# A change to a kernel

A Trainium2 kernel in raw Bass. Each change is traced through the code before it is run; then its result is given, and at the end why.

## The inputs

From the reference program:

~~~python
D_MODEL = 1024
BATCH = 1
SEQ = 512
DEPTH = 2
DEC_BATCH = 1
DEC_SEQ = 32
PAST_LEN = 256
CHUNK = 64
Q_BLOCK = 128
HEAD_DIM = 64
N_DIFF_HEADS = D_MODEL // 256
N_SB_HEADS = D_MODEL // 128
N_FOX_HEADS = D_MODEL // HEAD_DIM
DIFF_W = N_DIFF_HEADS * 2 * HEAD_DIM
SB_W = N_SB_HEADS * HEAD_DIM
FOX_W = N_FOX_HEADS * HEAD_DIM
ROPE_DIM = HEAD_DIM // 4
ROPE_THETA = 500000.0
N_EXPERTS = 16
N_GROUPS = 4
EXPERTS_PER_GROUP = N_EXPERTS // N_GROUPS
TOP_K = 2
D_EXPERT = D_MODEL // 2
N_EVEN = (DEPTH + 1) // 2
N_ODD = DEPTH // 2
FORGET_BIAS_INIT = 3.0
EPS = 1e-6
kernel_name = 'hybrid_stream_diff_sb_fox_moe_step'
_drawn_inputs = setup_inputs
def setup_inputs(seed: int = 0) -> dict:
    key = jax.random.key(seed)
    ks = iter(jax.random.split(key, 40))
    def nrm(shape, scale=1.0):
        return jax.random.normal(next(ks), shape, jnp.float32) * scale
    D = D_MODEL
    return {
        'x_prompt': nrm((BATCH, SEQ, D)),
        'x_sample': nrm((DEC_BATCH, DEC_SEQ, D)),
        'c_prompt': nrm((BATCH, D)),
        'c_sample': nrm((DEC_BATCH, D)),
        'cache_diff_k': nrm((N_EVEN, DEC_BATCH, PAST_LEN, N_DIFF_HEADS, 2 * HEAD_DIM)),
        'cache_diff_v': nrm((N_EVEN, DEC_BATCH, PAST_LEN, N_DIFF_HEADS, 2 * HEAD_DIM)),
        'cache_sb_k': nrm((N_EVEN, DEC_BATCH, PAST_LEN, N_SB_HEADS, HEAD_DIM)),
        'cache_sb_v': nrm((N_EVEN, DEC_BATCH, PAST_LEN, N_SB_HEADS, HEAD_DIM)),
        'cache_fox_k': nrm((N_ODD, DEC_BATCH, PAST_LEN, N_FOX_HEADS, HEAD_DIM)),
        'cache_fox_v': nrm((N_ODD, DEC_BATCH, PAST_LEN, N_FOX_HEADS, HEAD_DIM)),
        'cache_fox_logf': jax.nn.log_sigmoid(FORGET_BIAS_INIT + nrm((N_ODD, DEC_BATCH, PAST_LEN, N_FOX_HEADS))),
        'w_ada': nrm((DEPTH, D, 6 * D), 0.5 * D ** -0.5),
        'b_ada': nrm((DEPTH, 6 * D), 0.02),
        'norm_mix': 1.0 + nrm((DEPTH, D), 0.02),
        'norm_ffn': 1.0 + nrm((DEPTH, D), 0.02),
        'w_in_even': nrm((N_EVEN, D, 3 * DIFF_W + 3 * SB_W), D ** -0.5),
        'w_out_even': nrm((N_EVEN, DIFF_W + SB_W, D), (DIFF_W + SB_W) ** -0.5),
        'diff_lq1': nrm((N_EVEN, HEAD_DIM), 0.1),
        'diff_lk1': nrm((N_EVEN, HEAD_DIM), 0.1),
        'diff_lq2': nrm((N_EVEN, HEAD_DIM), 0.1),
        'diff_lk2': nrm((N_EVEN, HEAD_DIM), 0.1),
        'diff_subln': 1.0 + nrm((N_EVEN, 2 * HEAD_DIM), 0.02),
        'w_in_odd': nrm((N_ODD, D, 3 * FOX_W + N_FOX_HEADS), D ** -0.5),
        'b_forget': FORGET_BIAS_INIT + nrm((N_ODD, N_FOX_HEADS), 0.1),
        'w_out_odd': nrm((N_ODD, FOX_W, D), FOX_W ** -0.5),
        'w_router': nrm((D, N_EXPERTS), D ** -0.5),
        'b_router': nrm((N_EXPERTS,), 0.01),
        'w_gate': nrm((DEPTH, N_EXPERTS, D, D_EXPERT), D ** -0.5),
        'w_up': nrm((DEPTH, N_EXPERTS, D, D_EXPERT), D ** -0.5),
        'w_down': nrm((DEPTH, N_EXPERTS, D_EXPERT, D), D_EXPERT ** -0.5),
        'norm_final': 1.0 + nrm((D,), 0.02),
    }
def setup_inputs(seed=0):
    import zlib
    import numpy as np
    out = dict(_drawn_inputs(seed))
    spreads = {}
    factors = {}
    for name, (base, spread) in spreads.items():
        noise = np.random.default_rng([zlib.crc32(name.encode()), seed]).standard_normal(out[name].shape)
        drawn = base * np.exp(spread * noise) if base else spread * noise
        out[name] = __import__('jax').numpy.asarray(drawn.astype(out[name].dtype))
    for name, factor in factors.items():
        out[name] = (out[name] * factor).astype(out[name].dtype)
    return out
~~~

## The kernel

This version passes the check below. Parts that the changes do not touch are left out, as marked.

~~~python
from contextlib import ExitStack
import numpy as np
import concourse.bass as bass
from concourse import mybir
F32 = mybir.dt.float32
F32R = mybir.dt.float32r
BF16 = mybir.dt.bfloat16
I32 = mybir.dt.int32
ALU = mybir.AluOpType
ACT = mybir.ActivationFunctionType
X = mybir.AxisListType.X
P = 128
D = 1024
KD = D // P
SEQ, DEC, PAST = 512, 32, 256
NT = SEQ // P
TILES = NT + 1
TOK = SEQ + DEC
HD = 64
N_DIFF, N_SB, N_FOX = D // 256, D // 128, D // HD
QKV = 3 * D
CB = 512
NE, NG, EPG = 16, 4, 4
DE = D // 2
KE = DE // P
# ... lines 26 to 30 left out
HT_LEN = KD * TOK + P - DEC
def rows(t):
    return P if t < NT else DEC
# ... lines 34 to 37 left out
class Link:
    def __init__(self, eng, sem, base=0):
        self.eng, self.sem, self.base, self.n = eng, sem, base, 0
# ... lines 41 to 43 left out
    def wait(self):
        self.eng.wait_ge(self.sem, self.base + self.n)
# ... lines 46 to 48 left out
def encoder_step(nc, a, out, rope_dram):
    ctx = ExitStack()
    with ctx:
        def sb(name, shape, dt=F32):
            return ctx.enter_context(nc.sbuf_tensor(name, shape, dt))
        def sems(prefix, *names):
            return {n: ctx.enter_context(nc.semaphore(f"{prefix}_{n}")) for n in names}
# ... lines 56 to 61 left out
        def r32(ap):
            return bass.AP(tensor=rounded[ap.tensor.name], offset=ap.offset, ap=ap.ap)
# ... lines 64 to 81 left out
        causal_b = sb("causal_b", [P, P], BF16)
        chunk_b = sb("chunk_b", [P, P], BF16)
# ... lines 84 to 90 stand in the diff
        neg_from = sb("neg_from", [P, P])
        pick = sb("pick", [P, 32])
        ada_row = sb("ada_row", [2, CB])
# ... lines 94 to 99 stand in the diff
        lamv = work[:, 0:4 * HD].rearrange("p (n d) -> p n d", d=HD)
        lam = sb("lam", [P, 8])
# ... lines 102 to 118 left out
        bank = [ctx.enter_context(nc.psum_tensor(f"bank{i}", [P, 512], F32)) for i in range(8)]
# ... lines 120 to 122 left out
        g = sems("g", "settled", "phase", "const", "load_x", "load_small", "load_rest", "load_rope", "pre_w", "setup")
        out_sems = sems("out", "kv0_0", "kv0_1", "kv1_0", "kv1_1", "y")
        phase_no = {"pe": 0, "act": 0, "dve": 0, "pool": 0}
        def phase_end(name, eng):
            phase_no[name] += 1
            eng.drain()
            eng.sem_inc(g["phase"], 1)
            eng.wait_ge(g["phase"], 4 * phase_no[name])
        def settle(eng):
            eng.sem_inc(g["settled"], 1)
# ... lines 133 to 141 left out
        def setup_pool(pool):
            pool.memset(ident[:, :], 0.0)
            pool.memset(ident_b[:, :], 0.0)
            pool.memset(causal_b[:, :], 0.0)
            pool.memset(chunk_b[:, :], 0.0)
# ... lines 147 to 153 stand in the diff
            pool.memset(pick[:, :], 0.0)
            pool.memset(sel_b[:, :], 0.0)
# ... lines 156 to 160 left out
            for m in (ident, ident_b):
                pool.affine_select(out=m[:, :], in_=m[:, :], compare_op=ALU.not_equal, fill=1.0, base=0,
                                   pattern=[[-1, P]], channel_multiplier=1)
# ... lines 164 to 171 stand in the diff
            pool.affine_select(out=neg_from[:, :], in_=neg_from[:, :], compare_op=ALU.is_ge, fill=0.0, base=0,
                               pattern=[[-1, P]], channel_multiplier=1)
            for q in range(4):
                pool.drain()
                pool.affine_select(out=pick[:, 0:2], in_=pick[:, 0:2], compare_op=ALU.not_equal,
                                   fill=1.0, base=-32 * q, pattern=[[-1, 2]], channel_multiplier=1)
            for q in range(3):
                pool.drain()
                pool.affine_select(out=sel_b[:, :], in_=sel_b[:, :], compare_op=ALU.not_equal,
                                   fill=1.0, base=-32 * q, pattern=[[-1, N_FOX]], channel_multiplier=1)
# ... lines 182 to 209 left out
        def rest_sync(sp):
# ... lines 211 to 220 left out
            sp.dma_start(rope[0:DEC, NT, :, :].rearrange("p a b -> p (a b)"),
                         rope_dram[SEQ:TOK, :]).then_inc(g["load_rope"], 16)
            sp.dma_start(logf[:, 4:6, :], a["cache_fox_logf"][0, 0].rearrange("(t p) h -> p t h", p=P)).then_inc(g["load_rope"], 16)
        AD = sems("ada", "w0", "w1", "bias", "mv", "part", "sum", "row", "stored", "mix", "ffn", "out")
# ... lines 225 to 247 left out
        def ada_sum(pe, c, acc, pre=False):
            pe.wait_ge(AD["part"], c + 1)
            nc.tensor.matmul(acc[0:32, :], pick[:, :], ada_part(pre), start=True, stop=True).then_inc(AD["sum"], 1)
        def ada_copy(act, c, acc, pre=False):
# ... lines 252 to 309 left out
        def ada_act(act):
# ... lines 311 to 318 left out
            act.activation(r32(wf[:, 0, :]), wf[:, 1, :], ACT.Copy).then_inc(g["const"], 1)
            phase_end("act", act)
        def ada_dve(dve):
# ... lines 322 to 327 left out
            dve.tensor_tensor(r32(wf[:, 1, :]), wf[:, 1, :], f32(wf[:, 0, :]), ALU.subtract)
# ... lines 329 to 335 stand in the diff
            if name.startswith("norm_mix"):
                return mod1[0:r, 1, grp, :], mod1[0:r, 0, grp, :]
            return bc[0:r, A2, grp, :], bc[0:r, B2, grp, :]
        EV_A, EV_V = (0, 10, 15, 25), (0, 10, 15, 25)
        TILE_ORDER = (NT, 0, 1, 2, 3)
        def row_rstd(act, o, j, summed=None):
            s, t = NORM, TILE_ORDER[j]
            r = rows(t)
            z = rstd[0:r, t:t + 1]
            if summed is not None:
                act.wait_ge(CO["acc"], TILES * summed + j + 1)
            if j >= 1:
                act.wait_ge(s["square"], TILES * o + j)
            act.activation(junk[0:r, :], x[0:r, t, :], ACT.Square, accum_out=ss[0:r, t:t + 1]).then_inc(s["square"], 1)
            act.wait_ge(s["square"], TILES * o + j + 1)
            act.activation(z, ss[0:r, t:t + 1], ACT.Ln, scale=1.0 / D, bias=eps[0:r, :]).then_inc(s["self"], 1)
            act.wait_ge(s["self"], TILES * o + j + 1)
            act.activation(z, z, ACT.Exp, scale=-0.5).then_inc(s["rstd"], 1)
        def row_gains(dve, l):
            s, o = NORM, 2 * l
            dve.wait_ge(AD["mix"], 80 * (l + 1))
            for grp in range(2):
                scale = scale_shift(f"norm_mix{l}", NT * grp)[0]
                dve.scalar_tensor_tensor(out=scale, in0=scale, scalar=1.0, in1=normg[0:(P, DEC)[grp], :],
                                         op0=ALU.add, op1=ALU.mult).then_inc(s["gain"], 1)
            dve.wait_ge(s["gain"], 2 * o + 2)
        def row_scale(dve, l, j):
            s, o, t = NORM, 2 * l, TILE_ORDER[j]
            r = rows(t)
            dve.wait_ge(s["rstd"], TILES * o + j + 1)
            dve.scalar_tensor_tensor(out=h_rows[0:r, t, :], in0=x[0:r, t, :], scalar=rstd[0:r, t:t + 1],
                                     in1=scale_shift(f"norm_mix{l}", t)[0], op0=ALU.mult, op1=ALU.mult).then_inc(s["scaled"], 1)
        def row_shift(dve, l, j):
            s, o, t = NORM, 2 * l, TILE_ORDER[j]
            dve.wait_ge(s["scaled"], TILES * o + j + 1)
            dve.tensor_tensor(h_rows[:, t, :], h_rows[:, t, :], scale_shift(f"norm_mix{l}", t)[1], ALU.add).then_inc(s["shift_v"], 1)
        def row_bank(j, half):
            return bank[2 + (2 * j + half) % 4]
        def row_turned(j, half):
            return row_bank(j, half)[:, :].rearrange("p (k c) -> p k c", k=4)[:, :, 0:rows(TILE_ORDER[j])]
        def row_part(dst, j, half):
            return dst[:, 4 * half:4 * half + 4, cols(TILE_ORDER[j])]
        def row_high(act, l, j):
            s, o = NORM, 2 * l
            for half in range(2):
                act.wait_ge(s["tr"], 10 * o + 2 * j + half + 1)
                act.activation(r32(row_part(hT, j, half)), row_turned(j, half), ACT.Copy).then_inc(s["ev_a"], 1)
        def row_low(dve, l, j):
            s, o = NORM, 2 * l
            for half in range(2):
# ... lines 386 to 395 stand in the diff
                pool.wait_ge(s["scaled"], TILES * o + j + 1)
                pool.tensor_tensor(h_rows[0:r, t, :], h_rows[0:r, t, :], scale_shift(f"norm_mix{l}", t)[1],
                                   ALU.add).then_inc(s["shifted"], 1)
        def row_turn(pe, l, j):
            s, o, t = NORM, 2 * l, TILE_ORDER[j]
            r = rows(t)
            if j % 2 == 0:
                pe.wait_ge(s["shifted"], 3 * o + j // 2 + 1)
            else:
                pe.wait_ge(s["shift_v"], 2 * o + j // 2 + 1)
            if j >= 2:
                row_evicted(pe, l, j - 2)
            for half in range(2):
# ... lines 409 to 411 left out
                last.then_inc(s["tr"], 1)
        def row_evicted(pe, l, j):
            pe.wait_ge(NORM["ev_a"], EV_A[2 * l] + 2 * j + 2)
            pe.wait_ge(NORM["ev_v"], EV_V[2 * l] + 2 * j + 2)
        def lead_pe(pe, l, last_logits=None):
# ... lines 417 to 431 stand in the diff
            t = OUT_TILES[j]
            pe.wait_ge(s["ev_a"], EV_A[o] + j + 1)
            pe.wait_ge(s["ev_v"], EV_V[o] + j + 1)
            acc = bank[6][0:NE, cols(t)] if t < NT else bank[7][0:NE, 0:DEC]
            for k in range(KD):
                last = nc.tensor.matmul(acc, wr[:, k, :], hT[:, k, cols(t)], start=k == 0, stop=k == KD - 1)
            return last
        def split_product(acc, rows_hi, rows_lo, w_hi, w_lo, first, last):
            nc.tensor.matmul(acc, rows_hi, w_hi, start=first, stop=False)
            nc.tensor.matmul(acc, rows_hi, w_lo, start=False, stop=False)
            return nc.tensor.matmul(acc, rows_lo, w_hi, start=False, stop=last)
        def tile_cols(flat, k, t):
            c = TOK * k + P * t
            return r32(flat[:, c:c + P])
        NB, BW = 8, 3 * P
# ... lines 447 to 457 stand in the diff
        mixT = mix_flat[:, 0:KD * TOK].rearrange("p (k c) -> p k c", k=KD)
        def fuse_load(sp, l, b):
# ... lines 460 to 465 stand in the diff
            else:
                w = a["w_in_even"][0][:, 3 * CB * (b // N_DIFF):3 * CB * (b // N_DIFF + 1)].rearrange("(k p) (s c) -> p k s c", p=P, s=3)
                c0 = P * (b % N_DIFF)
            for h in range(2):
                dst = fu_raw[:, 4 * BW * h:4 * BW * (h + 1)].rearrange("p (k s c) -> p k s c", k=4, s=3)
                for k in range(4):
                    sp.dma_start(dst[:, k, :, :], w[:, 4 * h + k, :, c0:c0 + P]).then_inc(FU[f"raw{h}"], 16)
        def fuse_high(act, l, b, q):
# ... lines 474 to 480 stand in the diff
            dve.wait_ge(FU["hi"], 4 * (NB * l + b) + q + 1)
# ... lines 482 to 506 stand in the diff
            if l == 1:
                eng.wait_ge(FX["pv"], TILES * (b - 1))
            elif b - 2 < N_DIFF:
                eng.wait_ge(DF["pv"], TILES * (b - 1))
            else:
                eng.wait_ge(SB["pv"], TILES * (b - 1) - DIFF_UNITS)
# ... lines 513 to 528 stand in the diff
            c = 0
            for src, r in tiles:
# ... lines 531 to 537 left out
        F0 = sems("f0", "past0", "past1", "lam", "rope_self", "roped", "tr", "tr_ev", "o_ev")
        DF = sems("df", "s", "m", "e", "self_v", "w", "pt", "pt_ev", "pv", "sq", "ss", "self_a", "rs", "normed")
        SB = sems("sb", "z", "self_a", "e", "sp", "r", "tri", "w", "pv")
# ... lines 541 to 585 left out
        def even_pool(pool):
            heads = lambda n: a["cache_" + n][0, 0].rearrange("(t p) h d -> p t (h d)", p=P)
            def past(i):
                n, c0 = ("diff" if i < N_DIFF else "sb"), P * (i % N_DIFF)
                if i >= 2:
                    pool.wait_ge(F0["tr"], 3 * (i - 2) + 3)
                    if i - 2 < N_DIFF:
                        pool.wait_ge(DF["pv"], TILES * (i - 1))
                    else:
                        pool.wait_ge(SB["pv"], TILES * (i - 1) - DIFF_UNITS)
# ... lines 596 to 603 stand in the diff
                else:
                    names, d = ("sb_k", "sb_v"), slice(2 * (b - N_DIFF), 2 * (b - N_DIFF) + 2)
                for n, c0 in zip(names, (P, 2 * P)):
                    pool.dma_start(out[n + "_p"][0, 0, :, d, :].rearrange("(t p) h d -> p t (h d)", p=P),
                                 fu_rows[b % 2][:, 0:NT, c0:c0 + P]).then_inc(out_sems[f"kv0_{b % 2}"], 16)
                    pool.dma_start(out[n + "_s"][0, 0, :, d, :].rearrange("p h d -> p (h d)"),
                                 fu_rows[b % 2][0:DEC, NT, c0:c0 + P]).then_inc(out_sems[f"kv0_{b % 2}"], 16)
# ... lines 611 to 623 left out
            pool.wait_ge(NORM["gain"], 2)
# ... lines 625 to 634 left out
        def even_pe(pe):
# ... lines 636 to 640 left out
            def turn_q_k(i):
                if i >= 1:
                    unit_free(TILES * i - 2)
# ... lines 644 to 651 stand in the diff
            def turn_rest(i):
# ... lines 653 to 659 stand in the diff
                new = fu_rows[i % 2]
                transpose_to(bank[7], [(f0_pk[i % 2][:, 0, :], P), (f0_pk[i % 2][:, 1, :], P), (new[0:DEC, NT, P:2 * P], DEC),
                                       (new[0:DEC, NT, 0:P], DEC)], P).then_inc(F0["tr"], 1)
            def first(u):
# ... lines 664 to 666 left out
                elif u >= 2:
# ... lines 668 to 674 left out
            def diff_scores(u):
                i, t = u // TILES, u % TILES
                r, n = rows(t), nkeys(t)
                k0 = 0 if t < NT else SAMPLE
# ... lines 679 to 840 left out
        def even_act(act):
# ... lines 842 to 906 left out
            def q_out(i):
                act.wait_ge(F0["tr"], 3 * i + 1)
                if i >= 1:
                    scores_done(i)
                act.activation(f0_qT[:, 0:SEQ], fx_bank(TILES * i, 0)[:, :], ACT.Copy, scale=HD ** -0.5).then_inc(F0["tr_ev"], 1)
            def late_out(i):
                act.wait_ge(F0["tr"], 3 * i + 3)
# ... lines 914 to 916 left out
            def norm_square(m):
# ... lines 918 to 922 left out
                else:
                    act.wait_ge(F0["o_ev"], 2 * N_DIFF)
                    act.activation(df_sq_s.rearrange("p (h c) -> p h c", c=DEC), mixT[:, 0:N_DIFF, SEQ:TOK], ACT.Square).then_inc(DF["sq"], 1)
# ... lines 926 to 934 left out
                fuse_high(act, 0, 0, q)
# ... lines 936 to 952 stand in the diff
                if t < NT:
                    if i + 2 < NB:
# ... lines 955 to 959 left out
                    elif t == 3:
                        ada_copy(act, ada_chunk(i, 1), bank[7])
                    elif t == 0 and i == NB - 1:
# ... lines 963 to 979 left out
        def even_dve(dve):
# ... lines 981 to 1010 left out
            def rope_rows(b, t0, nt, r):
                n = nt * 32
                v = fu_rows[b % 2][0:r, t0:t0 + nt, 0:2 * P].rearrange("p t (h d) -> p t h d", d=HD)
# ... lines 1014 to 1021 left out
                dve.tensor_tensor(x1, t1, t2, ALU.subtract)
# ... lines 1023 to 1033 stand in the diff
                if i >= 1:
                    if i - 1 < N_DIFF:
                        dve.wait_ge(DF["s"], 2 * TILES * i)
                    else:
                        dve.wait_ge(SB["z"], 2 * TILES * (i - N_DIFF))
                dve.tensor_copy(f0_kT[:, 0:SEQ], fx_bank(TILES * i, 1)[:, :]).then_inc(F0["tr_ev"], 1)
            def mixed(i, late):
# ... lines 1041 to 1045 left out
                if late:
                    dve.tensor_copy(mixT[:, i, SEQ:TOK], bank[6][:, 0:DEC]).then_inc(F0["o_ev"], 1)
                else:
                    dve.tensor_copy(mixT[:, i, 0:SEQ], bank[6][:, :]).then_inc(F0["o_ev"], 1)
            def norm_apply(m):
# ... lines 1051 to 1053 left out
                else:
                    o, z = mixT[:, 0:N_DIFF, SEQ:TOK], df_sq_s.rearrange("p (h c) -> p h c", c=DEC)
# ... lines 1056 to 1062 left out
            row_gains(dve, 0)
            row_scale(dve, 0, 0)
# ... lines 1065 to 1070 stand in the diff
            row_low(dve, 0, 1)
            row_scale(dve, 0, 4)
            row_low(dve, 0, 2)
            row_low(dve, 0, 3)
            fuse_rows_dve(dve, 0, 1)
# ... lines 1076 to 1079 left out
            fuse_rows_dve(dve, 0, 3)
# ... lines 1081 to 1119 left out
        FG = sems("fg", "pe", "act", "dve", "self_a")
# ... lines 1121 to 1123 left out
        FX = sems("fx", "past0", "past1", "tr", "tr_ev", "s", "m", "e", "p", "pt", "pt_ev", "pv", "o_ev", "self_v")
# ... lines 1125 to 1136 left out
        def fox_sync(sp):
            ck = a["cache_fox_k"][0, 0].rearrange("(t p) h d -> p t (h d)", p=P)
            cv = a["cache_fox_v"][0, 0].rearrange("(t p) h d -> p t (h d)", p=P)
            def past(i):
                if i >= 2:
                    sp.wait_ge(FX["tr"], 3 * (i - 2) + 3)
                    sp.wait_ge(FX["pv"], TILES * (i - 1))
# ... lines 1144 to 1151 stand in the diff
                                 fu_rows[b % 2][:, 0:NT, c0:c0 + P]).then_inc(out_sems[f"kv1_{b % 2}"], 16)
                    sp.dma_start(out[n + "_s"][0, 0, :, d, :].rearrange("p h d -> p (h d)"),
                                 fu_rows[b % 2][0:DEC, NT, c0:c0 + P]).then_inc(out_sems[f"kv1_{b % 2}"], 16)
            fuse_load(sp, 1, 1)
            sp.wait_ge(NORM["shifted"], 9)
            sp.wait_ge(NORM["shift_v"], 6)
            past(0)
            past(1)
            sp.wait_ge(FG["act"], FG_ACT["rows"])
# ... lines 1161 to 1177 left out
        def fox_pool(pool):
            row_pool(pool, 1)
            pool.wait_ge(CO["acc"], TILES)
            pool.memset(d3_b[:, :], 0.0).then_inc(g["const"], 1)
# ... lines 1182 to 1187 stand in the diff
                        r_hi, r_lo = r32(hT[:, k, c0:c1]), r32(hT2[:, k, c0:c1])
                        last = split_product(acc[:, 0:c1 - c0], w_hi, w_lo, r_hi, r_lo, k == 0, k == KD - 1)
# ... lines 1190 to 1192 left out
            def gate_rows():
                pe.wait_ge(FG["dve"], FG_DVE["logf"])
                for t in range(TILES):
                    last = nc.tensor.transpose(bank[4][0:rows(t), N_FOX * t:N_FOX * t + N_FOX], fg_logf[:, cols(t)],
                                               ident[0:N_FOX, 0:N_FOX])
                last.then_inc(FG["pe"], 1)
# ... lines 1199 to 1211 stand in the diff
                new = fu_rows[i % 2]
                transpose_to(bank[7], [(fx_pk[i % 2][:, 0, :], P), (fx_pk[i % 2][:, 1, :], P), (new[0:DEC, NT, P:2 * P], DEC),
                                       (new[0:DEC, NT, 0:P], DEC)], P).then_inc(FX["tr"], 1)
            def scores(u):
                i, t = u // TILES, u % TILES
                r, n = rows(t), nkeys(t)
                if t == 0:
                    pe.wait_ge(FX["tr_ev"], 3 * i + 3)
                elif u >= 2:
                    pe.wait_ge(FX["pt_ev"], 2 * (u - 2) + 2)
                k0 = 0 if t < NT else SAMPLE
# ... lines 1223 to 1272 left out
            pe.wait_ge(FG["act"], FG_ACT["rows"])
# ... lines 1274 to 1303 left out
        def fox_act(act):
# ... lines 1305 to 1314 left out
            def turned(u):
# ... lines 1316 to 1319 left out
                for h in range(2):
                    act.wait_ge(FX["pt"], 2 * u + h + 1)
                    if t < NT:
                        act.activation(fx_pt[h][:, 0:r * n], fx_bank(u, h)[:, 0:r * n], ACT.Copy).then_inc(FX["pt_ev"], 1)
                    else:
                        act.activation(fx_pt[h][:, 0:2 * r], fx_bank(u, h)[:, 0:2 * r], ACT.Copy)
                        act.activation(fx_pt[h][0:DEC, 2 * r:3 * r], fx_bank(u, h)[0:DEC, 2 * r:3 * r],
                                       ACT.Copy).then_inc(FX["pt_ev"], 1)
            def q_out(i):
                act.wait_ge(FX["tr"], 3 * i + 1)
                if i >= 2:
                    act.wait_ge(FX["s"], 2 * TILES * (i - 1))
                act.activation(fx_qT[i % 2][:, 0:SEQ], fx_bank(TILES * i, 0)[:, :], ACT.Copy, scale=HD ** -0.5).then_inc(FX["tr_ev"], 1)
            def late_out(i):
                act.wait_ge(FX["tr"], 3 * i + 3)
# ... lines 1335 to 1344 left out
            row_high(act, 1, 1)
# ... lines 1346 to 1351 stand in the diff
            fuse_rows_act(act, 1, 2)
# ... lines 1353 to 1355 left out
            act.wait_ge(FG["dve"], FG_DVE["biased"])
# ... lines 1357 to 1363 stand in the diff
            late_out(0)
            act.wait_ge(FG["dve"], FG_DVE["rest"])
            act.activation(d3_b[64:64 + N_FOX, :], fg_res, ACT.Copy).then_inc(FG["act"], 1)
            act.wait_ge(FG["pe"], FG_PE["turned"])
            act.activation(logf[:, 0:NT, :], bank[4][:, 0:NT * N_FOX].rearrange("p (t h) -> p t h", h=N_FOX), ACT.Copy)
# ... lines 1369 to 1374 stand in the diff
                if t < NT:
# ... lines 1376 to 1391 left out
        def fox_dve(dve):
# ... lines 1393 to 1409 left out
            def k_out(i):
                dve.wait_ge(FX["tr"], 3 * i + 2)
                if i >= 2:
                    dve.wait_ge(FX["s"], 2 * TILES * (i - 1))
                dve.tensor_copy(fx_kT[i % 2][:, 0:SEQ], fx_bank(TILES * i, 1)[:, :]).then_inc(FX["tr_ev"], 1)
            def mixed(i, late):
                dve.wait_ge(FX["pv"], TILES * i + (TILES if late else NT))
                if late:
                    dve.tensor_copy(mixT[:, i, SEQ:TOK], bank[6][:, 0:DEC]).then_inc(FX["o_ev"], 1)
# ... lines 1419 to 1425 left out
            row_scale(dve, 1, 0)
# ... lines 1427 to 1432 stand in the diff
            row_low(dve, 1, 1)
# ... lines 1434 to 1438 left out
            row_low(dve, 1, 3)
            fuse_rows_dve(dve, 1, 1)
# ... lines 1441 to 1447 stand in the diff
            dve.tensor_scalar(fg_y[:, 0:SEQ], bank[7][0:N_FOX, :], bf_t[:, :], None, ALU.add)
            lk.do(dve.tensor_scalar(fg_y[:, SEQ:TOK], bank[6][0:N_FOX, 0:DEC], bf_t[:, :], None, ALU.add))
            dve.wait_ge(FG["pe"], FG_PE["past"])
# ... lines 1451 to 1457 stand in the diff
            lk.do(dve.tensor_copy(fg_late[:, PAST:PAST + DEC], fg_logf[:, SEQ:TOK]))
            dve.tensor_tensor_scan(fg_cum[:, 0:SEQ], ones[0:N_FOX, 0:1].to_broadcast([N_FOX, SEQ]), fg_logf[:, 0:SEQ], 0.0,
                                   ALU.mult, ALU.subtract)
            lk.do(dve.tensor_tensor_scan(fg_cum[:, SEQ:SEQ + PAST + DEC], ones[0:N_FOX, 0:1].to_broadcast([N_FOX, PAST + DEC]),
# ... lines 1462 to 1465 left out
            dve.tensor_copy(d2_b[0:N_FOX, :], fg_res).then_inc(FG["dve"], 1)
# ... lines 1467 to 1472 stand in the diff
                fuse_rows_dve(dve, 1, u + TILES)
# ... lines 1474 to 1494 left out
        OUT = sems("outp", "w0", "w1", "hi", "lo", "mm", "ev", "add")
# ... lines 1496 to 1499 left out
        def out_quarter(i):
            q = i % 4
            if 4 <= i < 8:
                c0, c1 = 2 * TOK * q + (P - DEC if q else 0), min(2 * TOK * (q + 1) + P - DEC, KD * TOK)
                return hT2_flat[:, c0:c1], hT_flat[:, c0:c1], mix_flat[:, c0:c1]
# ... lines 1505 to 1511 stand in the diff
        def out_high(act, l, i):
            hi, low, whole = out_quarter(i)
            if not 4 <= i < 8:
                act.wait_ge(OUT[f"w{i // 8}"], 16 * l + 16)
            act.activation(r32(hi), whole, ACT.Copy).then_inc(OUT["hi"], 1)
        def out_low(dve, l, i):
            hi, low, whole = out_quarter(i)
            dve.wait_ge(OUT["hi"], 12 * l + i + 1)
            dve.tensor_tensor(r32(low), whole, f32(hi), ALU.subtract).then_inc(OUT["lo"], 1)
        def kv_stored(eng, l):
            for n in range(2):
                eng.wait_ge(out_sems[f"kv{l}_{n}"], 16 * 2 * NB)
        def out_pe(pe, l):
            s, o = NORM, 2 * l + 1
            name = f"norm_ffn{l}"
            def product(j, n):
                t = OUT_TILES[j]
                hi, lo = (r32(v.rearrange("p (k c) -> p k c", k=KD)) for v in (out_hi[n], ring[:, 1 - n, :]))
                if j >= 2:
                    pe.wait_ge(OUT["ev"], 10 * l + 2 * (j - 2) + n + 1)
                for k in range(KD):
                    if j == 0 and k % 2 == 0:
                        pe.wait_ge(OUT["lo"], 12 * l + (4, 8)[n] + k // 2 + 1)
                    last = split_product(bank[2 * (j % 2) + n][:, :], tile_cols(hT2_flat, k, t), tile_cols(hT_flat, k, t),
                                         hi[:, k, :], lo[:, k, :], k == 0, k == KD - 1)
                last.then_inc(OUT["mm"], 1)
            def turn(j):
                t = OUT_TILES[j]
                r = rows(t)
                if j in OUT_POOL:
                    pe.wait_ge(s["shifted"], 3 * o + j + 1)
                else:
                    pe.wait_ge(s["shift_v"], 2 * o + j - 2)
                if j >= 1:
                    pe.wait_ge(s["ev_a"], EV_A[o] + j)
                    pe.wait_ge(s["ev_v"], EV_V[o] + j)
                for half in range(2):
# ... lines 1549 to 1551 left out
                    last.then_inc(s["tr"], 1)
# ... lines 1553 to 1564 left out
        def out_act(act, l):
# ... lines 1566 to 1572 left out
            def evacuate(j):
                act.wait_ge(s["tr"], 10 * o + 2 * j + 1)
                act.activation(hT[:, 0:4, cols(OUT_TILES[j])], turned(j, 0), ACT.Copy).then_inc(s["ev_a"], 1)
            for j, t in enumerate(OUT_TILES):
# ... lines 1577 to 1579 left out
                act.activation(junk[0:r, :], x[0:r, t, :], ACT.Square, accum_out=ss[0:r, t:t + 1]).then_inc(s["square"], 1)
# ... lines 1581 to 1605 left out
                dve.tensor_copy(hT[:, 4:8, cols(OUT_TILES[j])], turned(j, 1)).then_inc(s["ev_v"], 1)
# ... lines 1607 to 1621 left out
                    dve.tensor_tensor(h_rows[0:r, t, :], h_rows[0:r, t, :], scale_shift(name, t)[1], ALU.add).then_inc(s["shift_v"], 1)
# ... lines 1623 to 1630 left out
                pool.tensor_tensor(h_rows[0:r, t, :], h_rows[0:r, t, :], scale_shift(f"norm_ffn{l}", t)[1], ALU.add).then_inc(s["shifted"], 1)
# ... lines 1632 to 1906 left out
        def moe_pe(pe, l):
# ... lines 1908 to 1922 left out
            def gate_or_up(c, n):
# ... lines 1924 to 1929 left out
                acc = bank[2 if c == "g" else 3][:, :]
                hi, lo = (r32(v[c].rearrange("p (k c) -> p k c", k=KD)) for v in (m_high, m_low))
# ... lines 1932 to 1944 left out
            def down_before(n, last_down=False):
                pe.wait_ge(s["al"], n)
                hi, lo = (r32(v[slab_of("d", last_down)].rearrange("p (k c) -> p k c", k=KE)) for v in (m_high, m_low))
# ... lines 1948 to 2122 left out
            dve.tensor_tensor(x[0:r, t, :], x[0:r, t, :], y0, ALU.add).then_inc(s["acc"], 1)
# ... lines 2124 to 2228 left out
    half = HD // 4 // 2
# ... lines 2230 to 2250 left out
~~~

## The check

Each version is built for the chip and then run in the instruction-level simulator with its race detector on. The run must end, and the outputs must be finite and agree with the reference within bounds. A version can fail by a data race, a semaphore race, a deadlock, NaN or inf, wrong values, a read of memory that it has not written, or a refusal by the build. The simulator fills memory that was never written with NaN and refuses most reads of bytes that still belong to an earlier tile. The race detector takes semaphore waits and drains, with what follows from them, as order. Queue order serves between TensorE's matmuls and transposes, except in the row-tile case below; on another engine it does not order a compute instruction's write after an earlier compute instruction's read, whatever the distance. It also counts as data races, when nothing orders them, two engines on one PSUM bank and 32-partition quadrant, reads included; two matmuls from different row tiles of one tiling mode into one bank and quadrant; and two Pool instructions in which different Q7 cores both read or both write the same 16 partitions, the cores being counted from each operand's start partition. A wait on an engine's compute instruction covers its earlier compute instructions. Most reads of SBUF or PSUM bytes last written under another tensor's name are refused, padding included.

## Change 1, to the kernel above

~~~diff
--- before.py
+++ after.py
@@ -84,7 +84,6 @@
         strict_b = sb("strict_b", [P, P], BF16)
         ones = sb("ones", [P, P])
         neg_ones = sb("neg_ones", [P, P])
-        upto = sb("upto", [P, P])
         before_b = sb("before_b", [P, P], BF16)
         ones_b = sb("ones_b", [P, P], BF16)
         mask_b = sb("mask_b", [P, TILES * NE], BF16)
@@ -94,6 +93,7 @@
         eps = sb("eps", [P, 1])
         silu_c = sb("silu_c", [P, KD, 32])
         c_in = sb("c_in", [P, 2, KD])
+        sample_T = sb("sample_T", [P, KD, DEC])
         ss = sb("ss", [P, 8])
         rstd = sb("rstd", [P, 8])
         rope = sb("rope", [P, TILES, 2, 8])
@@ -147,7 +147,6 @@
             pool.memset(strict_b[:, :], 0.0)
             pool.memset(ones[:, :], 1.0)
             pool.memset(neg_ones[:, :], -1.0)
-            pool.memset(upto[:, :], 1.0)
             pool.memset(before_b[:, :], 1.0)
             pool.memset(ones_b[:, :], 1.0)
             pool.memset(neg_from[:, :], -1.0)
@@ -164,8 +163,6 @@
             pool.affine_select(out=causal_b[:, :], in_=causal_b[:, :], compare_op=ALU.is_ge, fill=NEG, base=0,
                                pattern=[[-1, P]], channel_multiplier=1)
             pool.affine_select(out=strict_b[:, :], in_=strict_b[:, :], compare_op=ALU.is_ge, fill=NEG, base=-1,
-                               pattern=[[1, P]], channel_multiplier=-1)
-            pool.affine_select(out=upto[:, :], in_=upto[:, :], compare_op=ALU.is_ge, fill=0.0, base=0,
                                pattern=[[1, P]], channel_multiplier=-1)
             pool.affine_select(out=before_b[:, :], in_=before_b[:, :], compare_op=ALU.is_ge, fill=0.0, base=-1,
                                pattern=[[1, P]], channel_multiplier=-1)
@@ -329,7 +326,7 @@
             phase_end("dve", dve)
         h_rows = arena[:, 0:TILES * D].rearrange("p (t d) -> p t d", d=D)
         junk = arena[:, 14336:15360]
-        NORM = sems("norm", "square", "rstd", "scaled", "shifted", "tr", "ev_a", "ev_v", "self", "gain", "shift_v", "pad")
+        NORM = sems("norm", "square", "rstd", "scaled", "shifted", "tr", "ev_a", "ev_v", "self", "gain", "shift_v", "smp")
         NORM_NO = {"norm_mix0": 0, "norm_ffn0": 1, "norm_mix1": 2, "norm_ffn1": 3}
         def scale_shift(name, t):
             r, grp = rows(t), group(t)
@@ -386,10 +383,15 @@
                 dve.wait_ge(s["ev_a"], EV_A[o] + 2 * j + half + 1)
                 dve.tensor_tensor(r32(row_part(hT2, j, half)), row_turned(j, half), f32(row_part(hT, j, half)),
                                   ALU.subtract).then_inc(s["ev_v"], 1)
+        def row_sample(dve, l):
+            s, o = NORM, 2 * l
+            for half in range(2):
+                dve.wait_ge(s["tr"], 10 * o + half + 1)
+                dve.tensor_copy(sample_T[:, 4 * half:4 * half + 4, :], row_turned(0, half)).then_inc(s["smp"], 1)
         def row_pool(pool, l):
             s, o = NORM, 2 * l
             for flat in (hT_flat, hT2_flat):
-                pool.tensor_copy(r32(flat[:, KD * TOK:HT_LEN]), ones[:, 0:P - DEC]).then_inc(s["pad"], 1)
+                pool.tensor_copy(r32(flat[:, KD * TOK:HT_LEN]), ones[:, 0:P - DEC])
             for j in (0, 2, 4):
                 t = TILE_ORDER[j]
                 r = rows(t)
@@ -417,15 +419,16 @@
             row_turn(pe, l, 0)
             row_turn(pe, l, 1)
             row_turn(pe, l, 2)
-            for t in range(TILES):
-                row_evicted(pe, l, min(t + 1, TILES - 1))
-                if t == NT:
-                    pe.wait_ge(NORM["pad"], 2 * l + 2)
-                    if last_logits:
-                        last_logits()
+            pe.wait_ge(NORM["smp"], 2 * l + 2)
+            fuse_sample(pe, l, 0, bank[6], 0, KD)
+            for t in range(NT):
+                row_evicted(pe, l, t + 1)
+                if t == NT - 1 and last_logits:
+                    last_logits()
                 fuse_product(pe, l, t, 0, KD)
                 if t + 3 < TILES:
                     row_turn(pe, l, t + 3)
+            fuse_product(pe, l, NT, 0, KD)
         RT = sems("rt", "logits", "e", "turned", "self", "mask", "pos", "cnt", "rows", "near", "far", "map", "slots", "h")
         def router_logits(pe, name, j):
             s, o = NORM, NORM_NO[name]
@@ -447,11 +450,12 @@
         UNITS = NB * TILES
         DIFF_UNITS = N_DIFF * TILES
         SAMPLE = SEQ
-        FU = sems("fu", "raw0", "raw1", "hi", "lo", "mm", "ev_a", "ev_v")
+        FU = sems("fu", "raw0", "raw1", "hi", "lo", "mm", "smp", "ev_a", "ev_v", "ev_s")
         ring_flat = ring[:, :, :].rearrange("p a b -> p (a b)")
         fu_raw = bc_flat[:, 0:KD * BW]
         fu_hi = [ring_flat[:, 2 * KD * BW * i:2 * KD * BW * i + KD * BW] for i in range(2)]
         fu_lo = [ring_flat[:, 2 * KD * BW * i + KD * BW:2 * KD * BW * (i + 1)] for i in range(2)]
+        SW = BW // 4
         by_row = lambda v: v.rearrange("p (k c) -> p k c", k=KD)
         fu_rows = [arena[:, TILES * BW * i:TILES * BW * (i + 1)].rearrange("p (t c) -> p t c", c=BW) for i in range(2)]
         mix_flat = arena[:, 10624:10624 + HT_LEN]
@@ -460,6 +464,7 @@
             g_b = NB * l + b
             if b >= 1:
                 sp.wait_ge(FU["lo"], 4 * g_b)
+                sp.wait_ge(FU["smp"], g_b)
             if l == 1:
                 w = a["w_in_odd"][0][:, 0:QKV].rearrange("(k p) (s c) -> p k s c", p=P, s=3)
                 c0 = P * b
@@ -474,7 +479,7 @@
             g_b = NB * l + b
             act.wait_ge(FU[f"raw{q // 2}"], 64 * g_b + 64)
             if b >= 2:
-                act.wait_ge(FU["mm"], TILES * (g_b - 1))
+                act.wait_ge(FU["mm"], NT * (g_b - 1))
             c = slice(2 * BW * q, 2 * BW * (q + 1))
             act.activation(r32(fu_hi[b % 2][:, c]), fu_raw[:, c], ACT.Copy).then_inc(FU["hi"], 1)
         def fuse_low(dve, l, b, q):
@@ -482,25 +487,51 @@
             c = slice(2 * BW * q, 2 * BW * (q + 1))
             dve.tensor_tensor(r32(fu_lo[b % 2][:, c]), fu_raw[:, c], f32(fu_hi[b % 2][:, c]), ALU.subtract).then_inc(FU["lo"], 1)
         def fuse_product(pe, l, n, k0, k1):
-            if n >= NB * TILES:
+            b, t = n // TILES, n % TILES
+            if b + t // NT >= NB:
                 return
-            b, t = n // TILES, n % TILES
+            if k0 == 0 and n >= 2:
+                fuse_rows_out(pe, l, n - 2)
+            if t == NT:
+                fuse_sample(pe, l, b + 1, bank[n % 2], k0, k1)
+                return
             hi, lo = r32(by_row(fu_hi[b % 2])), r32(by_row(fu_lo[b % 2]))
             for k in range(k0, k1):
                 if t == 0 and k % 2 == 0:
                     pe.wait_ge(FU["lo"], 4 * (NB * l + b) + k // 2 + 1)
-                if k == 0 and n >= 2:
-                    fuse_rows_out(pe, l, n - 2)
                 last = split_product(bank[n % 2][:, 0:BW], tile_cols(hT_flat, k, t), tile_cols(hT2_flat, k, t),
                                      hi[:, k, :], lo[:, k, :], k == 0, k == KD - 1)
             if k1 == KD:
                 last.then_inc(FU["mm"], 1)
+        def fuse_sample(pe, l, b, acc, k0, k1):
+            w = by_row(fu_raw)
+            for k in range(k0, k1):
+                if k % 4 == 0:
+                    pe.wait_ge(FU[f"raw{k // 4}"], 64 * (NB * l + b) + 64)
+                for q in range(4):
+                    last = nc.tensor.matmul(acc[DEC * q:DEC * (q + 1), 0:SW], sample_T[:, k, :], w[:, k, SW * q:SW * (q + 1)],
+                                            start=k == 0, stop=k == KD - 1)
+            if k1 == KD:
+                last.then_inc(FU["smp"], 1)
         def fuse_rows_out(eng, l, n):
             g_b, t = NB * l + n // TILES, n % TILES
-            if t % 2 == 0:
-                eng.wait_ge(FU["ev_a"], 3 * g_b + t // 2 + 1)
+            if t == NT:
+                sample_rows_out(eng, g_b + 1)
+            elif t % 2 == 0:
+                eng.wait_ge(FU["ev_a"], 2 * g_b + t // 2 + 1)
             else:
                 eng.wait_ge(FU["ev_v"], 2 * g_b + t // 2 + 1)
+        def prompt_rows_out(eng, g_b):
+            eng.wait_ge(FU["ev_a"], 2 * g_b + 2)
+            eng.wait_ge(FU["ev_v"], 2 * g_b + 2)
+        def sample_rows_out(eng, g_b):
+            eng.wait_ge(FU["ev_s"], 4 * (g_b + 1))
+        def sample_rows(act, l, b, acc):
+            act.wait_ge(FU["smp"], NB * l + b + 1)
+            fuse_rows_free(act, l, b)
+            for q in range(4):
+                act.activation(fu_rows[b % 2][0:DEC, NT, SW * q:SW * (q + 1)], acc[DEC * q:DEC * (q + 1), 0:SW],
+                               ACT.Copy).then_inc(FU["ev_s"], 1)
         def fuse_rows_free(eng, l, b):
             if b < 2:
                 return
@@ -513,16 +544,18 @@
             eng.wait_ge(out_sems[f"kv{l}_{b % 2}"], 16 * 4 * (b // 2))
         def fuse_rows_act(act, l, n):
             b, t = n // TILES, n % TILES
-            if n < NB * TILES and t % 2 == 0:
-                act.wait_ge(FU["mm"], UNITS * l + n + 1)
+            if n < NB * TILES and t in (0, 2):
+                act.wait_ge(FU["mm"], NT * (NB * l + b) + t + 1)
                 fuse_rows_free(act, l, b)
-                act.activation(fu_rows[b % 2][0:rows(t), t, :], bank[n % 2][0:rows(t), 0:BW], ACT.Copy).then_inc(FU["ev_a"], 1)
+                act.activation(fu_rows[b % 2][:, t, :], bank[n % 2][:, 0:BW], ACT.Copy).then_inc(FU["ev_a"], 1)
         def fuse_rows_dve(dve, l, n):
             b, t = n // TILES, n % TILES
-            if n < NB * TILES and t % 2 == 1:
-                dve.wait_ge(FU["mm"], UNITS * l + n + 1)
+            if n < NB * TILES and t in (1, 3):
+                dve.wait_ge(FU["mm"], NT * (NB * l + b) + t + 1)
                 fuse_rows_free(dve, l, b)
-                dve.tensor_copy(fu_rows[b % 2][0:rows(t), t, :], bank[n % 2][0:rows(t), 0:BW]).then_inc(FU["ev_v"], 1)
+                dve.tensor_copy(fu_rows[b % 2][:, t, :], bank[n % 2][:, 0:BW]).then_inc(FU["ev_v"], 1)
+        def sample_bank(b):
+            return bank[6] if b == 0 else bank[(TILES * b - 1) % 2]
         def fx_bank(u, h):
             return bank[2 + 2 * (u % 2) + h]
         def transpose_to(out_bank, tiles, np_):
@@ -596,8 +629,8 @@
                 pool.dma_start(f0_pk[i % 2], heads(n + "_k")[:, :, c0:c0 + P]).then_inc(F0[f"past{i % 2}"], 16)
                 pool.dma_start(f0_pv[i % 2], heads(n + "_v")[:, :, c0:c0 + P]).then_inc(F0[f"past{i % 2}"], 16)
             def store(b):
-                pool.wait_ge(FU["ev_a"], 3 * b + 3)
-                pool.wait_ge(FU["ev_v"], 2 * b + 2)
+                prompt_rows_out(pool, b)
+                sample_rows_out(pool, b)
                 if b < N_DIFF:
                     pool.wait_ge(F0["roped"], 2 * b + 2)
                     names, d = ("diff_k", "diff_v"), slice(b, b + 1)
@@ -644,8 +677,7 @@
                 if i < N_DIFF:
                     pe.wait_ge(F0["roped"], 2 * i + 1)
                 else:
-                    pe.wait_ge(FU["ev_a"], 3 * i + 2)
-                    pe.wait_ge(FU["ev_v"], 2 * i + 2)
+                    prompt_rows_out(pe, i)
                 for n in range(2):
                     transpose_to(fx_bank(TILES * i, n), [(fu_rows[i % 2][:, t, P * n:P * n + P], P) for t in range(NT)],
                                  P).then_inc(F0["tr"], 1)
@@ -653,7 +685,7 @@
                 if i < N_DIFF:
                     pe.wait_ge(F0["roped"], 2 * i + 2)
                 else:
-                    pe.wait_ge(FU["ev_a"], 3 * i + 3)
+                    sample_rows_out(pe, i)
                 pe.wait_ge(F0[f"past{i % 2}"], 32 * (i // 2) + 32)
                 if i >= 1:
                     pe.wait_ge(AD["row"], ada_chunk(i - 1, 1) + 1)
@@ -936,17 +968,20 @@
             row_high(act, 0, 0)
             row_high(act, 0, 1)
             row_high(act, 0, 2)
+            sample_rows(act, 0, 0, sample_bank(0))
             fuse_rows_act(act, 0, 0)
             row_high(act, 0, 3)
             row_high(act, 0, 4)
             fuse_rows_act(act, 0, 2)
             for q in range(4):
                 fuse_high(act, 0, 1, q)
-            fuse_rows_act(act, 0, 4)
+            sample_rows(act, 0, 1, sample_bank(1))
             q_out(0)
             late_out(0)
             for u in range(UNITS):
                 i, t = u // TILES, u % TILES
+                if t == 0 and 1 <= i < NB - 1:
+                    sample_rows(act, 0, i + 1, sample_bank(i + 1))
                 fuse_rows_act(act, 0, u + TILES)
                 if t == 0:
                     first(u)
@@ -1023,11 +1058,10 @@
                 dve.tensor_tensor(x2, t3, t4, ALU.add).then_inc(F0["roped"], 1)
                 dve.wait_ge(F0["roped"], 2 * b + 1 + (t0 == NT))
             def rope_prompt(b):
-                dve.wait_ge(FU["ev_a"], 3 * b + 2)
-                dve.wait_ge(FU["ev_v"], 2 * b + 2)
+                prompt_rows_out(dve, b)
                 rope_rows(b, 0, NT, P)
             def rope_sample(b):
-                dve.wait_ge(FU["ev_a"], 3 * b + 3)
+                sample_rows_out(dve, b)
                 rope_rows(b, NT, 1, DEC)
             def k_out(i):
                 dve.wait_ge(F0["tr"], 3 * i + 2)
@@ -1065,6 +1099,7 @@
             row_scale(dve, 0, 1)
             row_shift(dve, 0, 1)
             row_scale(dve, 0, 2)
+            row_sample(dve, 0)
             row_low(dve, 0, 0)
             row_scale(dve, 0, 3)
             row_shift(dve, 0, 3)
@@ -1144,8 +1179,8 @@
                 sp.dma_start(fx_pk[i % 2], ck[:, :, P * i:P * i + P]).then_inc(FX[f"past{i % 2}"], 16)
                 sp.dma_start(fx_pv[i % 2], cv[:, :, P * i:P * i + P]).then_inc(FX[f"past{i % 2}"], 16)
             def store(b):
-                sp.wait_ge(FU["ev_a"], 3 * (NB + b) + 3)
-                sp.wait_ge(FU["ev_v"], 2 * (NB + b) + 2)
+                prompt_rows_out(sp, NB + b)
+                sample_rows_out(sp, NB + b)
                 for n, c0 in (("fox_k", P), ("fox_v", 2 * P)):
                     d = slice(2 * b, 2 * b + 2)
                     sp.dma_start(out[n + "_p"][0, 0, :, d, :].rearrange("(t p) h d -> p t (h d)", p=P),
@@ -1182,6 +1217,7 @@
             phase_end("pool", pool)
         def fox_pe(pe):
             def gate_logits():
+                sample_rows_out(pe, NB)
                 for k in range(KD):
                     w_hi, w_lo = (r32(wf[:, i, N_FOX * k:N_FOX * k + P]) for i in range(2))
                     for acc, c0, c1 in ((bank[7], 0, SEQ), (bank[6], SEQ, TOK)):
@@ -1199,13 +1235,12 @@
             def turn_q_k(i):
                 if i >= 1:
                     pe.wait_ge(FX["pt_ev"], 2 * (TILES * i - 2) + 2)
-                pe.wait_ge(FU["ev_a"], 3 * (NB + i) + 2)
-                pe.wait_ge(FU["ev_v"], 2 * (NB + i) + 2)
+                prompt_rows_out(pe, NB + i)
                 for n in range(2):
                     transpose_to(fx_bank(TILES * i, n), [(fu_rows[i % 2][:, t, P * n:P * n + P], P) for t in range(NT)],
                                  P).then_inc(FX["tr"], 1)
             def turn_rest(i):
-                pe.wait_ge(FU["ev_a"], 3 * (NB + i) + 3)
+                sample_rows_out(pe, NB + i)
                 pe.wait_ge(FX[f"past{i % 2}"], 32 * (i // 2) + 32)
                 if i >= 1:
                     pe.wait_ge(AD["row"], i + 16)
@@ -1346,6 +1381,7 @@
             row_rstd(act, 2, 3, 0)
             row_high(act, 1, 2)
             row_rstd(act, 2, 4, 0)
+            sample_rows(act, 1, 0, sample_bank(0))
             fuse_rows_act(act, 1, 0)
             row_high(act, 1, 3)
             row_high(act, 1, 4)
@@ -1357,7 +1393,7 @@
             lk.do(act.activation(fg_e, fg_y, ACT.Abs))
             lk.do(act.activation(fg_e, fg_e, ACT.Exp, scale=-1.0))
             act.activation(fg_e, fg_e, ACT.Ln, bias=1.0).then_inc(FG["act"], 1)
-            fuse_rows_act(act, 1, 4)
+            sample_rows(act, 1, 1, sample_bank(1))
             q_out(0)
             act.wait_ge(FG["dve"], FG_DVE["second"])
             act.activation(d3_b[32:32 + N_FOX, :], d2_b[0:N_FOX, :], ACT.Copy).then_inc(FG["act"], 1)
@@ -1369,6 +1405,8 @@
             act.activation(logf[0:DEC, 6, :], bank[4][0:DEC, NT * N_FOX:TILES * N_FOX], ACT.Copy).then_inc(FG["act"], 1)
             for u in range(UNITS):
                 i, t = u // TILES, u % TILES
+                if t == 0 and 1 <= i < NB - 1:
+                    sample_rows(act, 1, i + 1, sample_bank(i + 1))
                 fuse_rows_act(act, 1, u + TILES)
                 if t == 0:
                     probs(u)
@@ -1427,6 +1465,7 @@
             combine(dve, 0, 2)
             row_scale(dve, 1, 1)
             row_shift(dve, 1, 1)
+            row_sample(dve, 1)
             row_low(dve, 1, 0)
             combine(dve, 0, 3)
             row_scale(dve, 1, 2)
@@ -1441,7 +1480,6 @@
             row_low(dve, 1, 4)
             fuse_low(dve, 1, 1, 0)
             fuse_low(dve, 1, 1, 1)
-            fuse_rows_dve(dve, 1, 3)
             lk = Link(dve, FX["self_v"])
             dve.wait_ge(FG["pe"], FG_PE["logits"])
             dve.wait_ge(g["load_rest"], 64)
@@ -1451,7 +1489,7 @@
             dve.tensor_copy(fg_late[:, 0:PAST], bank[5][0:N_FOX, 0:PAST]).then_inc(FG["dve"], 1)
             fuse_low(dve, 1, 1, 2)
             fuse_low(dve, 1, 1, 3)
-            k_out(0)
+            fuse_rows_dve(dve, 1, 3)
             dve.wait_ge(FG["act"], FG_ACT["log"])
             dve.scalar_tensor_tensor(out=fg_logf, in0=fg_y, scalar=0.0, in1=fg_e, op0=ALU.min, op1=ALU.subtract).then_inc(FG["dve"], 1)
             dve.wait_ge(FG["dve"], FG_DVE["logf"])
@@ -1467,6 +1505,7 @@
             dve.wait_ge(FG["dve"], FG_DVE["second"])
             dve.tensor_tensor(fg_res, fg_res, d2_b[0:N_FOX, :], ALU.subtract).then_inc(FG["dve"], 1)
             dve.drain().then_inc(FG["dve"], 1)
+            k_out(0)
             maxima(0)
             for u in range(UNITS):
                 i, t = u // TILES, u % TILES
@@ -1505,7 +1544,7 @@
             n, c = (0 if i < 4 else 1), slice(2 * CB * q, 2 * CB * (q + 1))
             return out_hi[n][:, c], ring[:, 1 - n, c], ring[:, 1 - n, c]
         def out_load_block(sp, l, n):
-            sp.wait_ge(FU["mm"], UNITS * (l + 1))
+            sp.wait_ge(FU["mm"], NT * NB * (l + 1))
             sp.dma_start(ring[:, 1 - n, :].rearrange("p (k c) -> p k c", k=KD),
                          a["w_out_even" if l == 0 else "w_out_odd"][0][:, CB * n:CB * n + CB].rearrange("(k p) c -> p k c", p=P)
                          ).then_inc(OUT[f"w{n}"], 16)
~~~

### Trace

1. The hunks, in order.
- `upto` allocation, memset and `affine_select` removed.
- New SBUF tensor `sample_T` [P, KD, DEC], fp32.
- NORM semaphore "pad" becomes "smp".
- New `row_sample` on VectorE: copies `row_turned(0, half)` into `sample_T`. `row_pool` loses its pad increment.
- `lead_pe`: waits on smp, runs `fuse_sample` into bank[6], loops over NT tiles, then `fuse_product(pe, l, NT, ...)`. The pad wait is gone.
- FU gains "smp" and "ev_s"; SW = 384 // 4 = 96.
- `fuse_load` waits on FU smp; `fuse_high` counts mm by NT.
- `fuse_product` sends t == NT to `fuse_sample` for block b + 1; new `fuse_sample`, `sample_rows`, `prompt_rows_out`, `sample_rows_out`.
- `fuse_rows_act` handles t in (0, 2), `fuse_rows_dve` t in (1, 3); new `sample_bank`.
- Stores, turns and rope switch to the new wait helpers.
- `even_act` and `fox_act` call `sample_rows`; `even_dve` and `fox_dve` call `row_sample` before `row_low(…, 0)`.
- `gate_logits` waits `sample_rows_out(pe, NB)`.
- `fox_dve` moves `fuse_rows_dve(dve, 1, 3)` and `k_out(0)` later.
- `out_load_block` waits for mm at NT * NB * (l + 1).

2. What `row_sample` reads. TILE_ORDER[0] = NT, so j = 0 is the sample tile, 32 rows. `row_bank(0, half) = bank[2 + half]`: bank[2] and bank[3]. `row_turned` views the bank as [128, 4, 128] and cuts it to [128, 4, 32], on all 128 partitions, so all four quadrants. The destination slice `sample_T[:, 4*half:4*half+4, :]` is [128, 4, 32]; shapes agree. The wait `s["tr"] >= 10*o + half + 1` gives 1 and 2 for l = 0, and 21 and 22 for l = 1. `row_turn(pe, l, 0)` increments tr once per half, so TensorE's write is ordered before the copy.

3. Who else reads bank[2] and bank[3] in that window? `row_high(act, l, 0)`: `act.wait_ge(s["tr"], 10 * o + 2 * j + half + 1)`, which is 1 and 2 for l = 0, then `act.activation(r32(row_part(hT, 0, half)), row_turned(0, half), ACT.Copy)`. These are the same banks, the same partitions and the same wait values as in step 2.

4. Is the VectorE read ordered after the ScalarE read? In the passing code the VectorE reader of these banks is `row_low`, which waits `s["ev_a"] >= EV_A[o] + 2*j + half + 1`, the completion of ScalarE's read. `row_sample` has no such wait and stands before `row_low(dve, 0, 0)`. The earlier printed waits on VectorE in `even_dve` are:
- `row_gains`: AD mix and gain.
- `row_scale(0, 0..2)`: `s["rstd"]` at 1, 2, 3.
- `row_shift(0, 1)`: its own `scaled`.

Only the rstd waits refer to ScalarE. They cover `row_high(act, 0, 0)` only if ScalarE runs `row_rstd` for j = 2 after it. The printed order in `even_act` is `fuse_high(act, 0, 0, q)` at line 935, then `row_high` 0, 1, 2 with no `row_rstd` between or after them up to `q_out(0)`. Lines 926 to 934 are left out; the printed sequence holds no rstd increment after `row_high(act, 0, 0)`. An rstd increment after `late_out(0)` cannot be the one meant, since `q_out(0)` depends on tiles that `row_scale(0, 2)` feeds. So rstd = 3 precedes `row_high(act, 0, 0)` and says nothing of it.

5. Is the ScalarE read ordered after the VectorE read instead? `row_high(act, 0, 0)` waits on tr only. tr = 1 follows from `row_turn(pe, 0, 0)`, whose printed wait is `shifted >= 1` from Pool, which follows `scaled >= 1`; that is VectorE's `row_scale(0, 0)`, earlier than `row_sample`. The `fuse_high` calls before it wait on `FU["raw…"]` at 64, a DMA. NORM smp is waited on by TensorE alone, after `row_turn` 0, 1 and 2. No chain leads from `row_sample` to `row_high(act, 0, 0)`. Two engines therefore read bank[2], then bank[3], in every quadrant with no order. The Trainium skill, page "PSUM — Partial Sum Buffer", states that a ScalarE read with a VectorE read on one bank and quadrant raises the collision error, and the check counts that pair as a data race. This is a fault in layer 0, at the first normalised tile.

6. Overwrite of banks 2 and 3. `row_turn(pe, l, 2)` reuses bank[2 + 4 % 4] = bank[2] and bank[3], after `row_evicted(pe, l, 0)`: ev_v >= 2 for l = 0. That count comes from `row_low(dve, 0, 0)`, which follows `row_sample` on VectorE, and a wait on an engine's compute instruction covers its earlier compute instructions. This closes.

7. Legality of `fuse_sample`. The stationary operand `sample_T[:, k, :]` is [128, 32] fp32, the moving one is [128, 96] fp32 from `fu_raw`, the output is partitions 32q to 32q + 32 by 96 columns. The Trainium skill, page "TensorE: Matmul & The Clock Gate", puts column tiles at PSUM partitions 32j to 32j + 32 with positions 0/32/64/96, which q = 0..3 matches. All four share the row tile. Each group's `start=k == 0` clears bits only in its own quadrant, so the four interleaved groups stay independent. That page also notes an unsupported quadrant 3 in its XBUS description; whether the builder refuses partition 96 cannot be read from the printed lines. `sample_rows` reads partitions 32q onward and writes partitions 0 to 31 on ScalarE; a single-input copy, with 4 × 96 = 384 columns covered.

8. Counts. mm rises 4 per block: `fuse_rows_act` for b = 1, t = 2 waits 4 + 3 = 7; the last total is 32 per layer, matching `out_load_block`. smp rises once for block 0, then at n = 4, 9, …, 34 for blocks 1 to 7; n = 39 has b + 1 = 8 and returns. That is 8 per layer, matching `NB*l + b + 1`. ev_s rises 4 per block on one engine. `fuse_load` for b = 1 waits smp >= 1 before overwriting `fu_raw`, which closes TensorE's read; raw waits at 64 per block cover four DMAs of 16 each.

9. Banks 0 and 1. n = 4 writes bank[0] after `fuse_rows_out(2)`, ev_a >= 2. `sample_bank(1) = bank[4 % 2]` = bank[0] agrees, and `sample_bank(7) = bank[34 % 2]` = bank[0] agrees with n = 34. n = 6 waits ev_s >= 8, the evacuation of block 1's sample rows. In `even_act`, `sample_rows(0, 1)` follows `fuse_high(0, 1, q)` and needs only raw of block 1; no cycle appears in the printed lines.

10. Bank 6 in layer 1. `gate_logits` writes it after ev_s >= 36, which `sample_rows(act, 1, 0)` supplies before `row_high(act, 1, 3)`. TensorE calls it at t = 3, after smp = 9 was raised, so the wait can be met.

11. The removed pad wait. `tile_cols(hT_flat, k, t)` now runs with t <= 3, ending at 544·7 + 512 = 4320 < 4352, short of the pad. `out_pe` still reads the pad, after phase barriers with drains. Any remaining use of `upto` would lie in lines left out.

12. Weighing. Counts and bank reuse close in steps 6 to 11. A refusal over the column tile at partition 96 is possible but not shown. The unordered pair of step 5, ScalarE's `row_high(act, 0, 0)` and VectorE's `row_sample(dve, 0)` on bank[2], lacks an ordering on every schedule and comes first in the run. The forecast is a data race, a PSUM bank conflict.

Verdict before the run: it fails with a data race (chance of passing: 7 in 100).

### Result

The version failed with a data race.

~~~text
PsumBankConflict: PSUM bank conflict (core 0): Activation READ(bank2) and the earlier DVE READ(bank2) both use PSUM bank 2, partitions 0-31, and nothing orders them: the earlier instruction is DVE instruction #24 and engine Activation is only synchronized with DVE instructions through #20.
Prior Instruction I-9252 : DVE TensorCopy wait:S[norm_tr]>=1 out=[dt.float32@sample_T_set:[[256, 128], [1, 128]]] in=[dt.float32@bank2_set:[[512, 128], [128, 4], [1, 32]]]  update:S[norm_smp]++1
Current Instruction I-6935 : ACT Activation wait:S[norm_tr]>=1 out=[dt.float32r@hT_r_49_set+512:[[4448, 128], [544, 4], [1, 32]]] in=[dt.float32@bank2_set:[[512, 128], [128, 4], [1, 32]], 0, 1, 0] func=ActivationFunctionType.Copy  update:S[norm_ev_a]++1
~~~

## Trying a fix

Steps 3 to 5 found this fault. The DVE TensorCopy (#24, `norm_tr` >= 1, output `sample_T`) is `row_sample` at half 0; the Activation, also waiting only `norm_tr` >= 1, is `row_high(act, 0, 0)`. DVE waits for `ev_a` instead, as `row_low` does, in both layers and halves.

~~~diff
--- before.py
+++ after.py
@@ -387,5 +387,5 @@
             s, o = NORM, 2 * l
             for half in range(2):
-                dve.wait_ge(s["tr"], 10 * o + half + 1)
+                dve.wait_ge(s["ev_a"], EV_A[o] + half + 1)
                 dve.tensor_copy(sample_T[:, 4 * half:4 * half + 4, :], row_turned(0, half)).then_inc(s["smp"], 1)
         def row_pool(pool, l):
~~~

`ev_a` counts ScalarE's finished bank reads, and each follows its own `tr` wait, so the copy comes after both the transpose and the ScalarE read. `row_low(dve, l, 0)` stands next and needs the same counts, so no new cycle arises. The main risk is a hidden fault: `fuse_sample` makes TensorE a new reader of `fu_raw`, and a left-out writer of `bc_flat` may not wait for `FU["smp"]`. A pass is somewhat more likely than not. Chance of passing: 64 in 100.

The patched version passed the check.

The run confirms the wait on `ev_a` and shows no second fault; the patched version was not run on a chip. The patch cures the fault: each of `row_sample`'s two reads now follows `row_high`'s read of the same bank. It fixes one order for each pair of reads, and keeps all of the change. The forecast's doubt about a left-out writer of `bc_flat` was a guess, and no such fault showed.

## Why change 1 failed

The rule comes from the check and from the Trainium skill, page "PSUM — Partial Sum Buffer": two engines on one bank and quadrant at the same time collide, reads against reads included, and the check counts such a pair as a race where nothing orders it. By that page a chip is harmed too: overlapping reads raise the collision error and return wrong data (not run on a chip). Before the change the VectorE reader of these banks, `row_low`, was protected by its wait on `s["ev_a"]`.

The trace in hindsight. Step 5 decided it, on the pair that steps 3 and 4 set up. Step 9 is false where it says that `sample_rows(0, 1)` "needs only raw of block 1": it waits for `FU["smp"]` at 2, which TensorE raises at n = 4, behind `fuse_rows_out(pe, 0, 2)` and `row_evicted(pe, 0, 4)`. The ScalarE evacuations among these, `fuse_rows_act(act, 0, 2)` and `row_high(act, 0, 4)`, stand earlier in `even_act`, so on that engine its finding of no cycle is kept, and the patched version ran to its end. Step 4 rested on left-out lines for the place of `row_rstd`. Its "Only the rstd waits refer to ScalarE" is false: `fuse_rows_dve(dve, 0, 1)` needs `FU["lo"]` at 4, so block 0's `fuse_low`, which waits for ScalarE's `FU["hi"]`, stands earlier, in left-out lines before `row_gains(dve, 0)`. That wait covers only `fuse_high(act, 0, 0, q)` and ScalarE's compute instructions before it, all of which precede `row_high(act, 0, 0)`, so the finding is kept. Step 11 rested on phase barriers that are only partly printed and on unprinted uses of `upto`. The doubt in step 7 is settled for the check: the patched version keeps the output at partition 96 and passed.

To carry over. When a change adds a second engine's access to a PSUM bank that another engine reads or writes, check that in each 32-partition quadrant that both touch, waits or drains order the two accesses, in either direction; a shared wait on the TensorE producer alone leaves two readers unordered.
